# A change to a kernel

A Trainium2 kernel in Tile. Each change is traced through the code before it is run; then its result is given, and at the end why.

## The inputs

From the reference program:

~~~python
D_MODEL = 1024
BATCH = 1
SEQ = 2048
DEPTH = 1
D_MIX = D_MODEL
GLA_WIDTH = D_MIX // 2
GLA_HEADS = 4
GLA_DK = GLA_WIDTH // 2 // GLA_HEADS
GLA_DV = GLA_WIDTH // GLA_HEADS
GLA_RANK = 16
GLA_TAU = 16.0
GLA_CHUNK = 64
DSA_WIDTH = D_MIX - GLA_WIDTH
DSA_HEADS = 8
DSA_DH = DSA_WIDTH // DSA_HEADS
DSA_PATTERN = ((128, 1), (512, 4), (2048, 16))
DSA_BLOCK = 128
REL_BUCKETS = 32
REL_MAX_DIST = 2048
D_FF = 4 * D_MODEL
EPS = 1e-6
NEG = -1e30
IN_SPLITS = (
    GLA_HEADS * GLA_DK,
    GLA_HEADS * GLA_DK,
    GLA_WIDTH,
    GLA_WIDTH,
    GLA_RANK,
    DSA_WIDTH,
    DSA_WIDTH,
    DSA_WIDTH,
)
D_IN = sum(IN_SPLITS)
kernel_name = "hymba_gla_dilated_swa_block"
_drawn_inputs = setup_inputs
def setup_inputs(seed: int = 0) -> dict:
    key = jax.random.key(seed)
    ks = jax.random.split(key, 16)
    f32 = jnp.float32
    nrm = lambda k, shape, scale: jax.random.normal(k, shape, f32) * scale
    return {
        "x": jax.random.normal(ks[0], (BATCH, SEQ, D_MODEL), f32),
        "attn_norm_g": 1.0 + nrm(ks[1], (DEPTH, D_MODEL), 0.02),
        "w_in": nrm(ks[2], (DEPTH, D_MODEL, D_IN), D_MODEL ** -0.5),
        "gla_gate_w2": nrm(ks[3], (DEPTH, GLA_RANK, GLA_HEADS * GLA_DK), GLA_RANK ** -0.5),
        "gla_gate_b": nrm(ks[4], (DEPTH, GLA_HEADS * GLA_DK), 0.1),
        "gla_norm_g": 1.0 + nrm(ks[5], (DEPTH, GLA_WIDTH), 0.02),
        "rel_bias": nrm(ks[6], (REL_BUCKETS, DSA_HEADS), 0.1),
        "w_out": nrm(ks[7], (DEPTH, D_MIX, D_MODEL), D_MIX ** -0.5),
        "mlp_norm_g": 1.0 + nrm(ks[8], (DEPTH, D_MODEL), 0.02),
        "w_ff1": nrm(ks[9], (DEPTH, D_MODEL, D_FF), D_MODEL ** -0.5),
        "w_ff2": nrm(ks[10], (DEPTH, D_FF, D_MODEL), D_FF ** -0.5),
        "final_norm_g": 1.0 + nrm(ks[11], (D_MODEL,), 0.02),
    }
def setup_inputs(seed=0):
    import zlib
    import numpy as np
    out = dict(_drawn_inputs(seed))
    spreads = {}
    factors = {'attn_norm_g': 2.97,
     'gla_gate_b': 3.05,
     'gla_norm_g': 6.558,
     'rel_bias': 6.869,
     'mlp_norm_g': 10.689,
     'final_norm_g': 7.989}
    for name, (base, spread) in spreads.items():
        noise = np.random.default_rng([zlib.crc32(name.encode()), seed]).standard_normal(out[name].shape)
        drawn = base * np.exp(spread * noise) if base else spread * noise
        out[name] = __import__('jax').numpy.asarray(drawn.astype(out[name].dtype))
    for name, factor in factors.items():
        out[name] = (out[name] * factor).astype(out[name].dtype)
    return out
~~~

## The kernel

This version passes the check below. Parts that the changes do not touch are left out, as marked.

~~~python
import math
from contextlib import ExitStack
import numpy as np
import concourse.bass as bass
import concourse.tile as tile
from concourse import mybir
from concourse.masks import make_identity
F32 = mybir.dt.float32
FR = mybir.dt.float32r
I32 = mybir.dt.int32
AF = mybir.ActivationFunctionType
OP = mybir.AluOpType
AX = mybir.AxisListType
S = 2048
D = 1024
# ... lines 16 to 45 left out
t2 = a13 + a33
7 = a23 + t2
3 = a32 - t2
# ... lines 49 to 51 left out
t3 = a01 + a03
19 = t3 - 3
# ... lines 54 to 57 left out
SUMS = [line.split() for line in SUMS.splitlines()]
# ... lines 59 to 86 left out
def _product(line):
    left, right = line.split("|")
    sign, chained, *parts = left.split()
    read = lambda w: (w[0], int(w[1]), int(w[2]))
    return float(sign), chained == "c", [read(w) for w in parts], [read(w) for w in right.split()]
# ... lines 92 to 96 left out
def emit(tc, a, stop=99):
    nc = tc.nc
    V, A, G, T, SP = nc.vector, nc.scalar, nc.gpsimd, nc.tensor, nc.sync
    es = ExitStack()
    const = es.enter_context(tc.tile_pool(name="const", bufs=1))
    up = es.enter_context(tc.tile_pool(name="up", bufs=1))
    psum = es.enter_context(tc.tile_pool(name="psum", bufs=1, space=bass.MemoryType.PSUM))
    dram = es.enter_context(tc.tile_pool(name="dram", bufs=1, space=bass.MemoryType.DRAM))
    def ps(tag):
        return psum.tile([128, 512], F32, name="ps_" + tag, tag=tag, bufs=BANKS[tag])
    def slot(name, dt=F32, n=SLOT):
        return up.tile([128, SLOT], dt, name=name, tag="u", bufs=25)[:, :n]
    def view(t, shape):
        n = int(np.prod(shape))
        names = "abcd"[:len(shape)]
        return t[:, :n].rearrange(f"p ({' '.join(names)}) -> p {' '.join(names)}", **dict(zip(names, shape)))
    def bcast_row(ap, n):
        return bass.AP(tensor=ap.tensor, offset=ap.offset, ap=[[0, 128], [1, n]])
    def mm3(out, sh, sl, mh, ml, first, last, **kw):
        T.matmul(out, sh, mh, start=first, stop=False, **kw)
        T.matmul(out, sl, mh, start=False, stop=False, **kw)
        T.matmul(out, sh, ml, start=False, stop=last, **kw)
    def token_rows(ap, c, row, width=D):
        return bass.AP(tensor=ap.tensor, offset=ap.offset + c * 128 * row,
                       ap=[[row, 16], [16 * row, 8], [1, width]])
    A.preload_act_table_set("natural_log_exp_and_others")
    ident = const.tile([128, 128], F32, name="ident")
    make_identity(nc, ident)
    perm = const.tile([128, 128], F32, name="perm")
    G.memset(perm, 0.0)
    G.affine_select(out=perm, in_=perm, compare_op=OP.not_equal, fill=1.0, base=0, pattern=[[-1, 16], [-16, 8]],
# ... lines 128 to 143 left out
        A.activation(r, ssq, AF.Ln, bias=bias, scale=1.0 / width)
        A.activation(r, r, AF.Exp, scale=-0.5)
        return r
    def normed(src, dst, g):
        ss = stat()
        A.activation(dst, src, AF.Square, accum_out=ss)
        r = rstd_of(ss, D)
        V.scalar_tensor_tensor(dst, src, r, g, op0=OP.mult, op1=OP.mult)
    def split_transposed(src, dst, tags="cd"):
        for q in range(2):
            pv = view(ps(tags[q]), (4, 128))
            for k in range(4):
                T.transpose(pv[:, k, :], src[:, (4 * q + k) * 128:(4 * q + k + 1) * 128], ident)
            oh, ol = dst(q)
            A.activation(oh, pv, AF.Copy)
# ... lines 159 to 163 left out
    def T_at(m, c, b, cols=slice(0, 512)):
# ... lines 165 to 167 left out
        A.activation(e, e, AF.Exp, scale=-1.0)
        A.activation(e, e, AF.Ln, bias=1.0)
        V.scalar_tensor_tensor(e, p, 0.0, e, op0=OP.min, op1=OP.subtract)
    gqD = dram.tile([2, 128, S], F32, name="gqD")
    gkD = dram.tile([2, 128, S], F32, name="gkD")
    gvD = dram.tile([S, 512], F32, name="gvD")
    srD = dram.tile([S, 512], F32, name="srD")
    glD = dram.tile([S, 256], F32, name="glD")
    qD = [dram.tile([128, 2, S], F32, name=f"qD{p}") for p in range(4)]
    kD = [dram.tile([128, 2, S], F32, name=f"kD{p}") for p in range(4)]
    vD = dram.tile([S, 512], F32, name="vD")
    vN = dram.tile([S, 512], F32, name="vN")
# ... lines 180 to 186 stand in the diff
    x2 = a["x"].rearrange("o s d -> (o s) d")
    misc = slot("misc", FR)
    gB = misc[:, :D].bitcast(F32)
    w2b, w2raw = misc[:, D + 512:D + 768], misc[:50, D + 768:D + 1024]
    gTs = [misc[:, D + 768 + 128 * i:D + 896 + 128 * i] for i in range(2)]
    small = const.tile([128, 96], F32, name="small")
    lows = [misc[:, 2 * D:2 * D + 50], small[:, :50].bitcast(FR)]
    GP = 1056
    xp, bp, acc = slot("xp"), slot("bp"), [slot("acc") for _ in range(3)]
# ... lines 196 to 203 left out
    NG = len(groups)
    scales = {"dq": -0.125, "gq": 0.125}
    order, linked = (1, 2, 5, 6, 3, 7, 4), (1, 2, 6, 5, 7, 3, 4)
    chained = lambda g: groups[g % NG][2] == 128
    jobs = [(g, j) for g in range(2 * NG) for j in (linked if chained(g) else order)]
    swapped = [False, False]
    for g in range(2, 2 * NG):
        swapped.append(swapped[-1] == chained(g - 1))
    w_in = a["w_in"].rearrange("o (c p) n -> p (o c) n", p=128)
    raw_slots = [slot("wraw") for _ in range(2)]
    raws = [view(t, (2, 4, 264)) for t in raw_slots]
    combs = [slot("wcomb", FR) for _ in range(3)]
    TF = {j: [slot(f"tb{j}", FR) for _ in range(2 if j < 7 else 1)] for j in order}
    xt = slot("xt")
    TF[7].append(slot("wcomb", FR))
    TB = {j: [view(t, (4, 512)) for t in TF[j]] for j in order}
# ... lines 220 to 226 stand in the diff
            return raws[n][:, :, :, :w]
        return view(raw_slots[n][:, GP * (g % NG % 2):], (2, 4, 128))
    def load_w(g, n, k):
        if g < 2 * NG:
            _, c0, w = groups[g % NG]
            (SP if g < 2 or chained(g) else G).dma_start(raw_of(g, n)[:, k], w_in[:, 4 * k:4 * k + 4, c0 + n * w:c0 + n * w + w])
    def comb(at, w):
        t = view(combs[at % 3], (2, 4, max(w, 256)))
        return [t[:, q, :, :w] for q in range(2)]
    def prep(at):
# ... lines 237 to 239 left out
        kind, _, w = groups[g % NG]
        (a11, a12), (a21, a22) = [[raw_of(g, n)[:, k] for k in range(2)] for n in range(2)]
        hi, lo = comb(at, w)
        if chained(g):
            src = {1: a11, 2: a12, 6: a11, 5: a21, 7: a11, 3: a12, 4: a22}[j]
        else:
            src = {1: a11, 2: a12, 5: a21, 6: a21, 3: a12, 4: a22, 7: a21}[j]
        sc = scales.get(kind, 1.0)
        A.activation(hi, src, AF.Copy, scale=sc)
        if sc == 1.0:
            V.tensor_tensor(lo, src, hi.bitcast(F32), op=OP.subtract)
        else:
            V.scalar_tensor_tensor(lo, src, sc, hi.bitcast(F32), op0=OP.mult, op1=OP.subtract)
# ... lines 253 to 269 left out
    for g in range(2 * NG):
# ... lines 271 to 278 left out
        for j in order:
            FREE[g].setdefault(j, [])
    def gate(glow, t):
        gT, l = gTs[t % 2], lows[t % 2]
        hi = bass.AP(tensor=l.tensor, offset=l.offset, ap=[*l.ap[:1], [33, 2], [1, 16]])
        A.activation(hi, glow[:, None, :].to_broadcast([128, 2, 16]), AF.Copy)
        V.tensor_tensor(l[:, 17:33], glow, l[:, 0:16].bitcast(F32), op=OP.subtract)
        pt = ps("d")
        T.transpose(pt[:50, :128], l.bitcast(F32), ident)
        V.tensor_copy(gT[:50], pt[:50, :128])
        gated.append(t)
    def gate_product(t):
        gT = gTs[t % 2]
        pg = ps("d")[:, :256]
        T.matmul(pg, gT, w2b, start=True, stop=True)
# ... lines 294 to 301 left out
    def finish(g, n, k, i, q=None):
        kind, c0, w = groups[g % NG]
        tb = 2 * (g // NG) + k
        c = outputs(g)[2 * n + k]
        if w == 128:
            tk = slice(512 * tb, 512 * tb + 512)
            if kind in ("gq", "gk"):
                SP.dma_start((gqD if kind == "gq" else gkD)[n, :, tk], c[:, :512])
                return
            pr = (c0 - (DQ if kind == "dq" else DK)) // 128 + n
            lo, hi = c[:, :512], c[:, 512:1024].bitcast(FR)
            if q is None:
                q = lo
            elif kind == "dq":
                lo, hi = [by_rows(v) for v in (lo, hi)]
            A.activation(hi, q, AF.Copy)
            V.tensor_tensor(lo, q, hi.bitcast(F32), op=OP.subtract)
            SP.dma_start((qD if kind == "dq" else kD)[pr][:, :, tk], view(c, (2, 512)))
            return
        t = 4 * tb + i
        tk = slice(t * 128, t * 128 + 128)
        s = c[:, i * w:i * w + w]
        if kind == "gr":
            j = n * w
            m = min(w, 512 - j)
            if i == 3:
                G.dma_start(srD[512 * tb:512 * tb + 512, j:j + m].rearrange("(i p) n -> p i n", i=4),
# ... lines 329 to 339 left out
    def bank():
        banks[0] += 1
        return ps("acao"[banks[0] % 4])
    first_w = [[combs[1], TF[7][1]], [combs[0], combs[2]]]
    def prep_block(n, k):
        w = view(first_w[n][k], (2, 4, 256))
        split(w[:, 0], w[:, 1], raws[n][:, k, :, :256])
    def block(n, k, t):
# ... lines 348 to 350 left out
        q = held["first", n, t - e][:, 256 * e:256 * e + 256]
        B = TB[((1, 2), (4, 3))[t // 4][k]]
        W = view(first_w[n][k], (2, 4, 256))
        tk = slice(i * 128, i * 128 + 128)
        for c in range(4):
            mm3(q, B[0][:, c, tk], B[1][:, c, tk], W[:, 0, c], W[:, 1, c], k == c == 0, k == 1 and c == 3)
    def taken(n, t):
        i = t % 4
        A.activation(outputs(0)[2 * n + t // 4][:, 256 * i:256 * i + 512], held["first", n, t], AF.Copy)
        for m in (i, i + 1):
            finish(0, n, t // 4, m)
    def product(at, i):
        g, j = jobs[at]
        kind, _, w = groups[g % NG]
        two = w == 256
        e = i % 2 if two else 0
        root = {6: 1, 7: 1, 4: 1, 3: 5}.get(j, j) if chained(g) else j
        if e == 0 and root == j:
            held[j, i] = ps({1: "a", 2: "c", 5: "oc"[g % 2]}[j]) if chained(g) else bank()
        p = held[root, i - e]
        B, W = TB[j], comb(at, w)
        n = w
        if w == 128:
            n = 512
            for c in range(4):
                mm3(p, W[0][:, c], W[1][:, c], B[0][:, c], B[1][:, c], root == j and c == 0, c == 3,
                    skip_group_check=True)
        else:
            q = p[:, e * w:e * w + w]
            tk = slice(i * 128, i * 128 + 128)
            for c in range(4):
                mm3(q, B[0][:, c, tk], B[1][:, c, tk], W[0][:, c], W[1][:, c], c == 0, c == 3)
        def rest():
            if two and e == 0:
                return
            m = n * (1 + e)
            X, c11, c12, c21, c22 = [v[:, (i - e) * n:(i - e) * n + m] for v in (CX, *outputs(g))]
            q = p[:, :m]
            if kind == "dq":
                q, ix, i11, i12, i21, i22 = [v.rearrange(f"p (c {o}) -> p c r i", c=4, i=8) for v, o in
                                             ((q, "r i"), *((v, "i r") for v in (X, c11, c12, c21, c22)))]
            else:
                ix, i11, i12, i21, i22 = X, c11, c12, c21, c22
# ... lines 394 to 397 left out
            if chained(g):
                if j in (1, 6):
                    A.activation(ix, q, AF.Copy)
                elif j == 5:
                    A.activation(i22, q, AF.Copy)
                elif j == 4 and kind in ("dq", "dk"):
                    done((1, 0), q=q)
                elif j == 4:
                    A.activation(i21, q, AF.Copy)
# ... lines 407 to 411 left out
            elif j == 1:
                A.activation(ix, q, AF.Copy)
# ... lines 414 to 416 left out
            elif j == 5:
                A.activation(i22, q, AF.Copy)
# ... lines 419 to 435 left out
    def bias_rows():
        rb, oh, rbo = xp[:33, :8], view(xp[:33, 8:], (3, 384)), view(bp[:8], (3, 384))
# ... lines 438 to 440 left out
        yield
        V.tensor_scalar(rb[:32], rb[:32], -1.0, None, op0=OP.mult)
        for d in range(3):
            p = ps("d")
            T.matmul(p[:8, :384], rb, oh[:, d], start=True, stop=True)
            V.tensor_copy(rbo[:, d], p[:8, :384])
        SP.dma_start(rowD, rbo)
        yield
    def spread_bias(d, h):
        row = rowD[h:, d]
        tc.keep_in_program_order(
            SP.dma_start(rbD[d][h:h + 2].rearrange("h p n -> p h n"),
                         bass.AP(tensor=row.tensor, offset=row.offset, ap=[[0, 128], [3 * 384, 2], [1, 384]])))
    def split(hi, lo, src):
        A.activation(hi, src, AF.Copy)
        V.tensor_tensor(lo, src, hi.bitcast(F32), op=OP.subtract)
    def x_load(t, dst):
        SP.dma_start(dst, x2[t * 128:t * 128 + 128])
    X = {}
    def x_stat(t):
# ... lines 461 to 463 left out
        V.tensor_scalar(r, ss, 1.0 / D, EPS, op0=OP.mult, op1=OP.add)
        G.tensor_tensor(X[t], r, mhalf, op=OP.pow)
    def x_scale(t, cs=slice(0, D)):
        V.scalar_tensor_tensor(xs[t][:, cs], xs[t][:, cs], X[t], CX[:, cs], op0=OP.mult, op1=OP.mult)
    def transposed(xt, last=None, pin=False, by=ident):
        out = []
        for q in range(2):
            pv = view(ps("cd"[q]), (4, 128))
            for k in range(4):
                of = xt[:, (4 * q + k) * 128:(4 * q + k + 1) * 128]
                ins = T.transpose(pv[:, k, :], last if last is not None and 4 * q + k == 7 else of, by)
                if pin and q + k == 0:
                    tc.keep_in_program_order(ins)
            out.append(pv)
        return out
    def parts(j, i):
        return [v[:, :, i * 128:i * 128 + 128] for v in TB[j]]
    def kept(t, pv):
        for q in range(2):
            A.activation(view(xs[t][:, 512 * q:], (4, 128)), pv[q], AF.Copy)
    def first_half(t, pv):
        i = t % 4
        if t < 4:
            split(*parts(1, i), pv[0])
            split(*parts(2, i), pv[1])
            return
        t1, t2 = [view(xs[t][:, 512 * q:], (4, 128)) for q in range(2)]
        split(*parts(4, i), pv[0])
        split(*parts(3, i), pv[1])
        V.tensor_tensor(t1, pv[0], view(xs[i], (4, 128)), op=OP.subtract)
        V.tensor_tensor(t2, pv[1], t1, op=OP.subtract)
    def sum_parts(i):
        for q in range(2):
            split(*parts(5 + q, i), view(xs[i + 4][:, 512 * q:], (4, 128)))
    def sixth_sum(i):
        b21, t2 = [view(xs[k][:, 512:], (4, 128)) for k in (i, i + 4)]
        V.tensor_tensor(b21, b21, t2, op=OP.subtract)
# ... lines 501 to 515 stand in the diff
            yield
            for k in range(2):
                xt = xp[:, D * k:D * k + D]
                ss = stat()
                tc.keep_in_program_order(A.activation(bp[:, :D], xt, AF.Square, accum_out=ss))
                r = rstd_of(ss, D)
# ... lines 522 to 532 stand in the diff
                if j == 5:
# ... lines 534 to 540 stand in the diff
        if h == 0:
            tc.keep_in_program_order(ins)
    def load_head(h):
        pr, hh = divmod(h, 2)
        t = pairs[h] = [slot("qs", FR, S)]
        pin(SP.dma_start(t[0].bitcast(F32), qD[pr][64 * hh:64 * hh + 64].rearrange("r d s -> (r d) s")), h)
        yield
        for part in range(2):
            t.append(slot(f"k{part + 1}", FR, S))
            rows = kD[pr][64 * hh:64 * hh + 64, part]
            pin(SP.dma_start(t[-1].bitcast(F32), bass.AP(tensor=rows.tensor, offset=rows.offset,
                                                         ap=[[2 * S, 64], [0, 2], [1, S]])), h)
            yield
# ... lines 554 to 564 stand in the diff
    with tc.manual_schedule(engines={nc.tensor.engine, nc.vector.engine, nc.scalar.engine, nc.gpsimd.engine}):
        x_load(0, xs[0])
        g1, one = c11[:1, :D], c21[:1, :128]
        A.dma_start(g1, a["attn_norm_g"])
        V.memset(one, 1.0)
        load_w(0, 0, 0)
        x_load(1, xs[1])
        load_w(0, 0, 1)
# ... lines 573 to 579 left out
        gp = [ps("a") for _ in range(2)]
        for q in range(2):
            T.matmul(gp[q], one, g1[:, 512 * q:512 * q + 512], start=True, stop=True)
        V.tensor_copy(CX[:, :512], gp[0])
        x_scale(0, slice(0, 512))
        w = view(first_w[0][0], (2, 4, 256))
        A.activation(w[:, 0], raws[0][:, 0, :, :256], AF.Copy)
        A.activation(CX[:, 512:D], gp[1], AF.Copy)
        x_scale(0, slice(512, D))
        def low(ks):
            V.tensor_tensor(w[:, 1, ks], raws[0][:, 0, ks, :256], w[:, 0, ks].bitcast(F32), op=OP.subtract)
        low(slice(0, 2))
# ... lines 592 to 597 left out
        pv = turned(0)
        split(*parts(1, 0), pv[0])
        low(slice(2, 4))
        x_scale(1)
        split(*parts(2, 0), pv[1])
# ... lines 603 to 607 left out
        pv = turned(1)
# ... lines 609 to 614 left out
        pv = turned(2)
# ... lines 616 to 621 left out
        pv = turned(3)
# ... lines 623 to 639 left out
        pv = turned(4)
# ... lines 641 to 645 left out
        pv = turned(5)
# ... lines 647 to 650 left out
        pv = turned(6)
# ... lines 652 to 655 left out
        pv = turned(7)
# ... lines 657 to 672 left out
        for i in range(2):
            split(*parts(4, i), view(xs[i][:, 512:], (4, 128)))
            split(*parts(7, i), view(xs[i], (4, 128)))
        taken(1, 4)
        both(1, 6)
        split(*parts(4, 2), view(xs[2][:, 512:], (4, 128)))
        split(*parts(7, 2), view(xs[2], (4, 128)))
        both(1, 7)
        taken(1, 6)
        split(*parts(4, 3), view(xs[3][:, 512:], (4, 128)))
        split(*parts(7, 3), view(xs[3], (4, 128)))
# ... lines 684 to 687 left out
    for l in lows:
        A.activation(l[:, 16:50:33], pair, AF.Copy, scale=0.0, bias=1.0)
    for q in range(2):
        A.activation(w2b[:, 128 * q:128 * q + 128], ident, AF.Copy, scale=0.0)
    A.activation(w2b[:50], w2raw.bitcast(F32), AF.Copy)
    V.tensor_tensor(w2raw, w2raw.bitcast(F32), w2b[:50].bitcast(F32), op=OP.subtract)
    SP.dma_start(w2b[33:50].bitcast(F32), w2raw[33:].bitcast(F32))
    for gT in gTs:
        A.activation(gT, ident, AF.Copy, scale=0.0)
    wo = a["w_out"].rearrange("o (c p) n -> p (o c) n", p=128)
    wsD = {j: dram.tile([2, 128, 2, 2, 512], F32, name=f"wsD{j}") for j in (1, 12)}
    def split_wo():
        raw, pieces = view(slot("wsum"), (2, D)), view(slot("wsplit", FR), (2, 2, 512))
        for c in range(2):
            G.dma_start(raw[:, c], wo[:, c])
        yield
        for n in range(8):
            c, h = divmod(n, 2)
            p = pieces[:, h]
            r = raw[:, c % 2, 512 * h:512 * h + 512]
# ... lines 708 to 715 left out
    other, back, bias = second_half(), [], bias_rows()
    for at in range(7, len(jobs)):
        g = jobs[at][0]
        prep(at + 2)
        if at in (7 * NG - 7, 7 * NG - 6):
# ... lines 721 to 733 left out
        if at in OTHER:
# ... lines 735 to 742 left out
        if at in (len(jobs) - 13, len(jobs) - 10, len(jobs) - 9):
            next(heads)
        if at in (7 * NG + 3, 7 * NG + 5):
# ... lines 746 to 751 left out
    def load_v(pr, br, later=lambda n, f, *args: f(*args)):
# ... lines 753 to 755 left out
        src = vD[:, pr * 128:pr * 128 + 128]
# ... lines 757 to 766 left out
    def load_bias(d):
# ... lines 768 to 772 left out
        for h in range(8):
            base = rbD[d][h]
            dst = nb[2][:, h] if d == 2 else nb[3][:, h % 4]
# ... lines 776 to 784 left out
    def pack_q(h, br, part):
        if part == 0:
            packed[h, br] = slot("qp", FR, S)
        src, dst = pairs[h][0], packed[h, br]
        if br == 1:
            dst = dst[:, 512 * part:512 * part + 512].rearrange("e (r i) -> e i r", r=4)
            src = src[:, 512 * part:512 * part + 512].rearrange("e (i r) -> e i r", r=4)
        else:
            dst = dst.rearrange("e (r i) -> e r i", r=16)[:, 4 * part:4 * part + 4]
            src = src.rearrange("e (i r) -> e r i", r=16)[:, 4 * part:4 * part + 4]
# ... lines 795 to 847 left out
        def transpose(self):
            pb = ps("d")
            for i, (src, _, _, _, _) in enumerate(self.blocks):
                T.transpose(pb[:, i * 128:i * 128 + 128], src, ident)
                if i < len(self.blocks) - 1:
                    yield
            w = 128 * len(self.blocks)
            self.pt = work("pt")
            turn[0] ^= 1
            if turn[0]:
                A.activation(self.pt[:, :w], pb[:, :w], AF.Copy)
            else:
                V.tensor_copy(self.pt[:, :w], pb[:, :w])
            yield
# ... lines 862 to 874 left out
    def store_branch(pr, br, O, half=1):
        dst = boD[pr][br - 1]
# ... lines 877 to 888 left out
    def combine(pr, t0, n, loaded, X):
        ts = slice(t0, t0 + n)
        R = [outs[pr, 0][:, ts], *[r[:, t0 % 8:t0 % 8 + n] for r in loaded]]
        at = (small if t0 < 8 else gst["small"])[:, t0 // 4 % 2 * 48 if n == 4 else 0:]
        E, Z, M = view(at, (3, n, 2)), view(at[:, 6 * n:], (2, n, 2)), view(at[:, 10 * n:], (n, 2))
        nm = [r[:, :, 130:132] for r in R]
        den = [r[:, :, 0:130:129] for r in R]
        W = X if pr == 3 else G
        tc.keep_in_program_order(V.tensor_tensor(M, nm[0], nm[1], op=OP.min))
        V.tensor_tensor(M, M, nm[2], op=OP.min)
# ... lines 899 to 934 left out
    def gla_start():
# ... lines 936 to 939 left out
        G.memset(ua[:, :1792], 0.0)
# ... lines 941 to 960 left out
    def gla_load(t):
        if t < NT:
            tk = slice(t * 128, t * 128 + 128)
            SP.dma_start(gst["g"][t % 2], glD[tk])
            SP.dma_start(gst["gq"], gqD.rearrange("j p s -> p j s")[:, :, tk])
            SP.dma_start(gst["gk"], gkD.rearrange("j p s -> p j s")[:, :, tk])
    def gla_load_v(t):
        if t < NT:
            tk = slice(t * 128, t * 128 + 128)
            SP.dma_start(gst["gv"][t % 2], gvD[tk])
            SP.dma_start(gst["sr"][t % 2], srD[tk])
    def gla_decay(t):
        g, ep, em = gst["g"][t % 2], gst["ep"][t % 2], gst["em"][t % 2]
        pb = view(ps("o"), (2, 256))
        for j in range(2):
            T.matmul(pb[:, j, :130], g[:, j * 128:j * 128 + 128], gst["rT"], start=True, stop=True)
        A.activation(ep, pb[:, :, :130], AF.Exp)
        A.activation(em, pb[:, :, :128], AF.Exp, scale=-1.0)
        G.tensor_tensor(em, em, gst["gk"], op=OP.mult)
        for s in range(2):
            r = slice(64 * s, 64 * s + 64)
            G.tensor_tensor(gst["eq"][t % 2][r, :, s], ep[r, :, :128], gst["gq"][r], op=OP.mult)
        if t:
            G.tensor_tensor(gst["w"][t % 2], gst["ep"][1 - t % 2][:, :, 129], ep[:, :, 128], op=OP.mult)
    def gla_scores(t):
        em, pa = gst["em"][t % 2], view(ps("o"), (4, 128))
        for j in range(2):
            T.matmul(pa[:, 2 * j:2 * j + 2], em[:, j], gst["eq"][t % 2][:, j], start=True, stop=True)
        V.copy_predicated(gst["AT"], gst["cm"][:, None, :].to_broadcast([128, 4, 128]), pa)
    def gla_steps():
        gla_decay(0)
        yield
        gla_load(1)
        gla_scores(0)
        yield
        for t in range(NT):
# ... lines 997 to 1000 left out
            if more:
                gla_decay(t + 1)
                yield
            st, at, eq, em = gst["SS"], gst["AT"], gst["eq"][t % 2], gst["em"][t % 2]
            gv, sr, o, ss = gst["gv"][t % 2], gst["sr"][t % 2], gst["o"][t % 2], gst["ss"][t % 2]
            po = view(ps("o"), (2, 256))
            for j in range(2):
                for s in range(2):
                    h, oh = 2 * j + s, po[:, j, s * 128:s * 128 + 128]
                    T.matmul(oh, eq[:, j, s], st[:, j], start=True, stop=False)
                    T.matmul(oh, at[:, h], gv[:, h * 128:h * 128 + 128], start=False, stop=True)
            A.activation(o.rearrange("p (j s) e -> p j (s e)", s=2), po, AF.Copy)
# ... lines 1013 to 1016 left out
            yield
            if more:
                kn = gst["kn"]
                pk = view(ps("o"), (2, 128))
                for j in range(2):
                    T.transpose(pk[:, j], em[:, j], ident)
                A.activation(kn, pk, AF.Copy)
                gla_load(t + 2)
                gla_load_v(t + 1)
                yield
# ... lines 1027 to 1029 left out
            A.activation(lr, lr, AF.Copy, scale=-0.5)
            G.tensor_tensor(o, o, view(sr, (4, 128)), op=OP.mult)
            for h in range(4):
                A.activation(sg[:, h * 128:h * 128 + 128], sg[:, h * 128:h * 128 + 128], AF.Exp, bias=lr[:, h:h + 1])
            yield
            V.tensor_tensor(o, o, view(sg, (4, 128)), op=OP.mult)
            issue_later(4, token_rows(mixD, t, D, width=512), o.rearrange("p h e -> p (h e)"))
            if more:
                pi, w = view(ps("o"), (2, 256)), gst["w"][1 - t % 2]
                for j in range(2):
                    T.matmul(pi[:, j], kn[:, j], gv[:, j * 256:j * 256 + 256], start=True, stop=True)
                for s in range(2):
                    r = slice(64 * s, 64 * s + 64)
                    V.tensor_tensor(st[r], st[r], pi[r, :, s * 128:s * 128 + 128], op=OP.add)
                for j in range(2):
                    A.activation(st[:, j], st[:, j], AF.Copy, scale=w[:, j:j + 1])
                yield
# ... lines 1047 to 1059 left out
    def load_wo(c):
        if isinstance(c, tuple):
            load_parts(*c)
        else:
            raw = slot("woraw")[:, :D]
            SP.dma_start(raw, wo[:, c])
            w = WO[c - 4] = view(slot("wo", FR), (2, D))
            split(w[:, 0], w[:, 1], raw)
    wtD = dram.tile([4, 128, 2 * D], F32, name="wtD")
    def sum_wo(c):
        raw = slot("wtsum")
        for k in range(2):
            SP.dma_start(raw[:, D * k:D * k + D], wo[:, c + 4 * k])
        yield
        A.activation(raw[:, :D], raw[:, :D], AF.Copy, scale=gn[:, c:c + 1])
        yield
        b11, b12, b21, b22 = [raw[:, 512 * k:512 * k + 512] for k in range(4)]
        for n, (dst, x, y) in enumerate(((b12, b12, b11), (b22, b22, b12), (b21, b21, b22), (b11, b22, b11))):
            G.tensor_tensor(dst, x, y, op=OP.subtract)
            if n < 3:
                yield
        issue_later(4, wtD[c], raw[:, :2 * D])
        yield
# ... lines 1083 to 1089 stand in the diff
    for part in range(4):
        pack_q(0, 2, part)
    ring["pes"], ring["pts"] = view(slot("pe"), (4, 512)), view(slot("pt"), (4, 512))
    vs = {}
    for d in (2, 1, 0):
        load_bias(d)
        vs[0, d] = load_v(0, d)
        if d == 2:
            gla_start()
    def alternate(*streams):
        streams = list(streams)
        while streams:
            for x in list(streams):
                if next(x, streams) is streams:
# ... lines 1104 to 1119 left out
    got, running = {}, {}
    def combine_at(pr, t0, n, at, steps):
        if at is not None:
            at_unit(at + AHEAD, lambda: got.update({(pr, t0 // 8): combine_load(pr, t0 // 8)}))
        def step():
            if (pr, t0) not in running:
                running[pr, t0] = combine(pr, t0, n, got[pr, t0 // 8], V if pr == 3 and t0 % 8 else G)
# ... lines 1127 to 1129 left out
    for pr in range(4):
# ... lines 1131 to 1133 left out
        for hh, br in seq:
# ... lines 1135 to 1141 left out
            if br == 2 and first:
# ... lines 1143 to 1145 left out
                if hh == 0:
                    for half in range(2):
                        combine_at(pr - 1, 8 * half, 8, first - 2 + 7 * half, [first + 4 + 7 * half + n for n in range(8)])
# ... lines 1149 to 1166 left out
        tr, pv, sc = iter(()), iter(()), iter(())
# ... lines 1168 to 1190 left out
    for _ in gla:
        pass
    for k in range(NU + LAG + AHEAD, max(plan) + 1):
        for f, *args in plan.get(k, ()):
            f(*args)
    issue(NU + 99)
    if stop <= 2:
        es.close()
# ... lines 1199 to 1222 stand in the diff
        t2, t4, t3 = [view(v, (4, 128)) for v in (x[:, 0, :512], x[:, 0, 512:], x[:, 1, :512])]
        V.tensor_tensor(b12, b12, b11, op=OP.subtract)
        V.tensor_tensor(t2, b22, b12, op=OP.subtract)
        V.tensor_tensor(t4, b21, t2, op=OP.subtract)
        V.tensor_tensor(t3, t2, b11, op=OP.subtract)
        store_T(t, (5, b12), (6, t2), (4, t4), (7, t3))
    turns = [0]
    def token_pieces(half, first, pace):
        parts_at = {}
        for n in range(14):
            parts_at.setdefault(first + n * pace // 100, []).append(n)
# ... lines 1234 to 1240 stand in the diff
                    rb.append(slot("rb"))
                for n in range(4):
                    load(n)
            for n in parts_at.get(at, ()):
                j = order[n // 2]
# ... lines 1246 to 1253 stand in the diff
    mxs, xhs = {}, {}
    def load_mix(p):
        if p < 8:
            u = mxs[p] = view(slot("mx"), (2, D))
            for e in range(2):
                t = tiles[2 * p + e]
                to = D - 128 if t < 8 else D
                for cs in (slice(0, 512), slice(512, to)) if p == 0 else (slice(0, to),):
                    SP.dma_start(u[:, e, cs], mixD[t * 128:t * 128 + 128, cs])
    def load_x(p, pin=False):
        if p < 8:
            u = xhs[p] = view(slot("xh"), (2, D))
            for e in range(2):
                t = tiles[2 * p + e]
                ins = SP.dma_start(u[:, e], x2[t * 128:t * 128 + 128])
                if pin:
                    tc.keep_in_program_order(ins)
    def mix_block(p, e, q, tag):
        t = tiles[2 * p + e]
        pv = view(ps(tag), (4, 128))
        for k in range(4):
            of = mxs[p][:, e, (4 * q + k) * 128:(4 * q + k + 1) * 128]
            T.transpose(pv[:, k], outs[3, 0][:, t, 1:129] if t < 8 and 4 * q + k == 7 else of, ident)
        return pv
    w1 = a["w_ff1"].rearrange("o (c p) n -> p (o c) n", p=128)
    NP = FF // 256
    order = (1, 2, 6, 5, 7, 3, 4)
    apart = [(g, j) for g in range(2) for j in order]
# ... lines 1282 to 1284 left out
    def load_w1(g, halves=(0, 1)):
        if g < 2 * NP:
# ... lines 1287 to 1289 left out
            for k in halves:
                G.dma_start(raw1[g % 2][:, 4 * k:4 * k + 4], w1[:, 4 * k:4 * k + 4, g0:g0 + 256])
    def prep1(at):
# ... lines 1293 to 1298 left out
        split(c[:, 0], c[:, 1], {1: a11, 2: a12, 6: a11, 5: a21, 7: a11, 3: a12, 4: a22}[j])
# ... lines 1300 to 1308 left out
    def bank():
        tags.append(tags.pop(0))
        return ps(tags[-1])
    xs1, ring1, even, odd, sums1, banks = [], [], [], [], [], {}
    def act_block(name, cs):
        i, k = int(name[1]), int(name[2])
        t, lo = divmod(i, 2)
        return cs[k % 2][:, 2 * (k // 2) + t, 256 * lo:256 * lo + 256]
    def act_sums(half, q, cs, which):
# ... lines 1318 to 1320 left out
        for name, _, x, op, y in which:
            at = MADE.index(int(name)) if name[0] != "t" else None
            value = lambda v: (act_block(v, cs) if v[0] == "a" else temps[:, int(v[1])] if v[0] == "t"
                               else outs_[:, MADE.index(int(v)) % 8])
            dst = temps[:, int(name[1])] if at is None else outs_[:, at % 8]
            V.tensor_tensor(dst, value(x), value(y), op=OP.add if op == "+" else OP.subtract)
            if at is not None and at % 2:
                SP.dma_start(actD[at - 1:at + 1, :, q, half].rearrange("r p s -> p r s"), outs_[:, at % 8 - 1:at % 8 + 1])
            yield
    def product1(at):
        g, j = jobs1[at]
        half, gh = divmod(g, NP)
# ... lines 1333 to 1335 left out
        cs = even if par == 0 else odd
        if len(cs) < (2, 1)[par]:
            cs.append(view(slot("acc1"), (4, 512)))
        C4 = cs[q % len(cs)]
        X = xs1[0][:, 512 * par:512 * par + 512]
# ... lines 1341 to 1345 left out
        B, W = TB[j], combs0[at % 4]
        for c in range(4):
            mm3(p, W[:, 0, c], W[:, 1, c], B[0][:, c], B[1][:, c], c == 0 and j in (1, 2, 5), c == 3,
                skip_group_check=True)
# ... lines 1350 to 1352 left out
        def single(n):
            for r, name in SINGLE.items():
                if int(name[2]) % 2 == par and 2 * (int(name[2]) // 2) + int(name[1]) // 2 == n:
                    SP.dma_start(actD[AT[r], :, q, half], act_block(name, both))
        if j in (1, 6, 5):
            A.activation(c22 if j == 5 else X, p, AF.Copy)
# ... lines 1359 to 1366 left out
        elif j == 3:
# ... lines 1368 to 1370 left out
            if par:
                sums1.append(act_sums(half, q, both, SUMS[EARLY:LATE]))
        else:
# ... lines 1374 to 1376 left out
            sums1.append(act_sums(half, q, both, SUMS[LATE:] if par else SUMS[:EARLY]))
# ... lines 1378 to 1381 left out
    order = (1, 2, 6, 5, 7, 3, 4)
    combs0, raw0, held0 = [], [], {}
    def raw_block(p, e, q):
        if p < 8:
            if not raw0:
                raw0.append(view(slot("ar"), (4, 4, 128)))
            A.activation(raw0[0][:, 2 * e + q], mix_block(p, e, q, "c"), AF.Copy)
    def prep0(g):
# ... lines 1390 to 1395 left out
        j, c = order[g % 7], combs0[g % 4]
        split(c[:, 0], c[:, 1], {1: a11, 2: a12, 6: a11, 5: a21, 7: a11, 3: a12, 4: a22}[j])
# ... lines 1398 to 1423 left out
        V.tensor_tensor(x, b, x, op=OP.add)
# ... lines 1425 to 1433 left out
    for at in range(4):
# ... lines 1435 to 1439 left out
        if at in (0, 2):
# ... lines 1441 to 1453 left out
        parts_ = 2 if at < 2 else 1
# ... lines 1455 to 1546 left out
    def output(C, row, i, late=None, last=False):
        scr = fin["scr"][:, 512 * (i % 2):512 * (i % 2) + 512]
# ... lines 1549 to 1587 left out
    def taken(ph, i, p):
        done = [k for k, n in done_at.items() if ph == (n if n > NPH - 4 else n + 1)]
        late = {k: m for _, k, m in PRODUCTS[ph][3] if k in done} if ph == NPH - 1 else {}
        half, block = divmod(i, 2)
# ... lines 1592 to 1606 left out
    def mm2(p, n, c, i, first):
        l, r = comb_a[n % 3], comb_b[n % 3]
        tk = slice(i * 128, i * 128 + 128)
        mm3(p, l[:, 0, c, tk], l[:, 1, c, tk], r[:, 0, c], r[:, 1, c], first and n % 4 == 0 and c == 0,
            n % 4 == 3 and c == 1, skip_group_check=True)
    for at in range(len(jobs1)):
# ... lines 1613 to 1615 left out
        if at in (1, 2, 4):
# ... lines 1617 to 1703 left out
~~~

## The check

Each version is built for the chip and then run in the instruction-level simulator with its race detector on. The run must end, and the outputs must be finite and agree with the reference within bounds. A version can fail by a data race, a semaphore race, a deadlock, NaN or inf, wrong values, a read of memory that it has not written, or a refusal by the build. The simulator fills memory that was never written with NaN and refuses most reads of bytes that still belong to an earlier tile. Tile gives a tile its slot at its first write; tiles of one tag take their slots in the order in which the code first writes them, while other ready work may be reordered; a deadlock over slots is found when the kernel is built.

## Change 1, to the kernel above

~~~diff
--- before.py
+++ after.py
@@ -180,7 +180,7 @@
     boD = [[dram.tile([S, 132], F32, name=f"boD{p}_{b}") for b in range(2)] for p in range(4)]
     mixD = dram.tile([S, D], F32, name="mixD")
     hD = dram.tile([S, D], F32, name="hD")
-    hTD = dram.tile([2, 7, 128, 4, 512], F32, name="hTD")
+    hTD = dram.tile([2, 7, 4, 128, 512], F32, name="hTD")
     actD = dram.tile([NPH, 128, 8, 2, 256], F32, name="actD")
     rowD = dram.tile([8, 3, 384], F32, name="rowD")
     rbD = [dram.tile([8, 128, 384], F32, name=f"rbD{d}") for d in range(3)]
@@ -220,7 +220,7 @@
     xs = [t[:, D * q:D * q + D] for t in (xp, bp) for q in range(2)] + [c22[:, :D], last[:, :D]]
     xs += [xt[:, D * q:D * q + D] for q in range(2)]
     gD, wD = dram.tile([1, D], F32, name="gD"), dram.tile([17, 256], F32, name="wD")
-    nTD = dram.tile([7, 128, 4, 512], F32, name="nTD")
+    nTD = dram.tile([7, 4, 128, 512], F32, name="nTD")
     def raw_of(g, n):
         w = groups[g % NG][2]
         if w > 128:
@@ -501,15 +501,23 @@
     def last_sums(i):
         b11, t2 = view(xs[i], (4, 128)), view(xs[i + 4][:, 512:], (4, 128))
         V.tensor_tensor(b11, t2, b11, op=OP.subtract)
-    def turn_blocks(dst, src):
-        dst = dst.rearrange("p (c t) -> p c t", t=128)
-        src = src.rearrange("p (c g t) -> p c g t", g=4, t=32)
-        for q in range(4):
-            for g in range(4):
-                SP.dma_start(dst[32 * g:32 * g + 32, :, 32 * q:32 * q + 32], src[32 * q:32 * q + 32, :, g])
+    def squares(dst, src):
+        V.transpose(dst.rearrange("p (g c t) -> p g c t", g=4, t=32), src.rearrange("p (c g t) -> p g c t", g=4, t=32))
+    def both_halves(v):
+        return [v.rearrange("p (g k n) -> p k g n", g=4, k=2)[:, k] for k in range(2)]
+    def load_turned(dst, src, n):
+        for g in range(4):
+            at = bass.AP(tensor=src.tensor, offset=src.offset + 128 * g + n * 8 * 32 * 512,
+                         ap=[[512, 32], [32 * 512, 8], [1, 128]])
+            (SP, G)[g % 2].dma_start(view(dst[32 * g:32 * g + 32], (8, 128)), at)
+    def split_turned(parts_, src, n, pin=False):
+        hi, lo = [v[:, :2048].rearrange("p (c b t) -> p b c t", c=4, t=32)[:, 8 * n:8 * n + 8] for v in parts_]
+        r = view(src, (8, 4, 32))
+        ins = A.activation(hi, r, AF.Copy)
+        if pin:
+            tc.keep_in_program_order(ins)
+        V.tensor_tensor(lo, r, hi.bitcast(F32), op=OP.subtract)
     def second_half():
-        whole = slice(0, 2 * D)
-        b = [view(xp[:, 512 * q:], (4, 128)) for q in range(4)]
         for i in range(4):
             for k in range(2):
                 SP.dma_start(xp[:, D * k:D * k + D], token_rows(x2, 8 + 4 * k + i, D))
@@ -522,11 +530,10 @@
                 V.scalar_tensor_tensor(xt, xt, r, gB, op0=OP.mult, op1=OP.mult)
             yield
             for k in range(2):
-                V.transpose(bp[:, D * k:D * k + D], xp[:, D * k:D * k + D])
-            turn_blocks(xp[:, whole], bp[:, whole])
-            yield
-            yield
-            (b11, b21, b12, b22), (t2, t4, t3) = b, [view(bp[:, 512 * q:], (4, 128)) for q in range(3)]
+                squares(bp[:, D * k:D * k + D], xp[:, D * k:D * k + D])
+                yield
+            (b11, b21), (b12, b22) = both_halves(bp[:, :D]), both_halves(bp[:, D:2 * D])
+            t2, t4, t3 = [view(xp[:, 512 * q:], (4, 128)) for q in range(3)]
             V.tensor_tensor(b12, b12, b11, op=OP.subtract)
             V.tensor_tensor(t2, b22, b12, op=OP.subtract)
             for j, v in ((2, b21), (1, b11), (5, b12), (6, t2), (3, b22), (4, t4), (7, t3)):
@@ -534,7 +541,7 @@
                     yield
                     V.tensor_tensor(t4, b21, t2, op=OP.subtract)
                     V.tensor_tensor(t3, t2, b11, op=OP.subtract)
-                SP.dma_start(nTD[j - 1][:, :, i * 128:i * 128 + 128], v)
+                SP.dma_start(view(nTD[j - 1, i], (4, 128)), v)
             yield
     pairs, outs = {}, {}
     def pin(ins, h):
@@ -554,11 +561,9 @@
     def reload(n):
         j, cs = order[n // 2], slice(1024 * (n % 2), 1024 * (n % 2) + 1024)
         t = (xp, bp)[n // 2 % 2][:, cs]
-        SP.dma_start(t, nTD[j - 1].rearrange("p c s -> p (c s)")[:, cs])
+        load_turned(t, nTD[j - 1], n % 2)
         def rest():
-            hi, lo = [v[:, cs] for v in TF[j]]
-            tc.keep_in_program_order(A.activation(hi, t, AF.Copy))
-            V.tensor_tensor(lo, t, hi.bitcast(F32), op=OP.subtract)
+            split_turned(TF[j], t, n % 2, True)
             if n + 4 < 14:
                 back.append(reload(n + 4))
         return rest
@@ -1083,7 +1088,7 @@
     def mix_wo(c):
         raw = slot("wtraw")
         for k in range(2):
-            SP.dma_start(raw[:, D * k:D * k + D], wtD[c, :, D * k:D * k + D])
+            (G if c else SP).dma_start(raw[:, D * k:D * k + D], wtD[c, :, D * k:D * k + D])
         for k, j in ((1, 5), (3, 6), (2, 4), (0, 7)):
             split(*block_view(j, c), raw[:, 512 * k:512 * k + 512])
     list(heads)
@@ -1199,24 +1204,20 @@
         return
     gs, bb = slot("gs"), slot("bb")
     gM, scr = gs[:, :D], gs[:, D:2 * D]
-    hb4 = [view(bb[:, 512 * q:], (4, 128)) for q in range(4)]
+    hb4 = [v for k in range(2) for v in both_halves(bb[:, D * k:D * k + D])]
     rb, TF, TB = [], {}, {}
     norms = []
     def store_T(t, *which):
         half, i = t // HT, t % 4
         for j, q in which:
-            SP.dma_start(hTD[half, j - 1][:, :, i * 128:i * 128 + 128], hb4[q] if isinstance(q, int) else q)
+            SP.dma_start(view(hTD[half, j - 1, i], (4, 128)), hb4[q] if isinstance(q, int) else q)
     def norm_row(h, t):
         ss = stat()
         A.activation(scr, h, AF.Square, accum_out=ss)
         r = rstd_of(ss, D)
-        V.scalar_tensor_tensor(h, h, r, gM, op0=OP.mult, op1=OP.mult)
+        V.scalar_tensor_tensor(scr, h, r, gM, op0=OP.mult, op1=OP.mult)
         k = t % HT // 4
-        for q in range(2):
-            pv = view(ps("c"), (4, 128))
-            for c in range(4):
-                T.transpose(pv[:, c], h[:, (4 * q + c) * 128:(4 * q + c + 1) * 128], ident)
-            A.activation(hb4[2 * k + q], pv, AF.Copy)
+        squares(bb[:, D * k:D * k + D], scr)
         store_T(t, *(((1, 0), (2, 1)) if k == 0 else ((3, 3),)))
     def norm_sums(t, x):
         b11, b21, b12, b22 = hb4
@@ -1234,7 +1235,7 @@
         piece = lambda n: rb[n // 2 % 2][:, 1024 * (n % 2):1024 * (n % 2) + 1024]
         def load(n):
             if n < 14:
-                SP.dma_start(piece(n), hTD[half, order[n // 2] - 1][:, 2 * (n % 2):2 * (n % 2) + 2].rearrange("p c s -> p (c s)"))
+                load_turned(piece(n), hTD[half, order[n // 2] - 1], n % 2)
         def step(at):
             if at == first - 4:
                 while len(rb) < 2:
@@ -1246,8 +1247,7 @@
                 if j not in TF:
                     TF[j] = [slot(f"hb{j}", FR) for _ in range(2)]
                     TB[j] = [view(v, (4, 512)) for v in TF[j]]
-                cs = slice(1024 * (n % 2), 1024 * (n % 2) + 1024)
-                split(*[v[:, cs] for v in TF[j]], piece(n))
+                split_turned(TF[j], piece(n), n % 2)
                 load(n + 4)
         return step
     tiles = [8 * half + i + 4 * k for half in range(2) for i in range(4) for k in range(2)]
~~~

### Trace

1. The diff, in order.
- `hTD` becomes `[2, 7, 4, 128, 512]` and `nTD` `[7, 4, 128, 512]`; element counts are unchanged.
- `turn_blocks` (16 SP DMAs per call) goes. New helpers are `squares` (one Vector transpose), `both_halves`, `load_turned` (4 DMAs on SP and G) and `split_turned`.
- `second_half`: the transposes go xp -> bp, the operands are strided halves of bp, and the temporaries move to xp. Stores go to `nTD[j - 1, i]`.
- `reload` uses `load_turned` and `split_turned`.
- `mix_wo`: DMAs for c > 0 go to G.
- `hb4`, `store_T` and `norm_row` use bb with `squares`; the ps("c") transposes go. `token_pieces` loads and splits in the new layout.

2. DRAM sizes. Old `nTD`: 7*128*4*512; new: 7*4*128*512, equal. `nTD[j - 1, i]` is [128, 512], and `view(..., (4, 128))` gives [128, 4, 128], the same shape as the operands `both_halves` returns. For bp[:, :1024], `(g k n)` with g=4, k=2 gives n=128, so half k covers columns 256*g' + 128*k + n. The shapes close.

3. What layout must bp hold? This is worked backwards from the reader. `load_turned(dst, src, n)` for g writes partitions 32g..32g+31 from offset 128*g + n*131072, pattern [[512, 32], [16384, 8], [1, 128]]. So dst[32g+r, b, m] = DRAM row 32*(8n+b)+r, column 128g+m. The last element for n=1, g=3 is 131072 + 384 + 31*512 + 7*16384 + 127 = 262143, the last of 4*128*512. No access leaves the tensor.

4. `split_turned` reads that as (8, 4, 32) = (b, c', t). It writes `hi` through `(c b t) -> p b c t`, c=4, t=32, hence 16 values of b, of which 8n..8n+7 are taken. Column = 512*c' + 32*(8n+b) + t. The products read `B[0][:, c, tk]`, with feature 128*c+partition on the partitions and tokens on the columns. So column 128g + 32c' + t of a stored row 32q+r must be feature 128c' + 32g + r at token 32q+t. With `both_halves`, bp column 256g + 32c + t must therefore hold block (c, g) of the source, c = 0..7. bp has to be g-major.

5. Does `squares` write g-major? The line is `V.transpose(dst.rearrange("p (g c t) -> p g c t", g=4, t=32), src.rearrange("p (c g t) -> p c g t", g=4, t=32))`. On the destination the right side names the axes in the same order as the left: strides 256, 32, 1 with counts 4, 8, 32. Its traversal is columns 0..1023 in order. On the source, read in the order of its left side, c=8, g=4, t=32 have strides 128, 32, 1: also columns 0..1023 in order. Neither view permutes anything; only the labels differ, on this reading.

6. First trips by hand, on this reading. The Trainium skill ("VectorE: DVE Perf Modes") says this transpose handles independent 32x32 blocks, so block number k of the read stream goes to block k of the write stream.
- k=0: source (c=0, g=0), destination columns 0..31, as needed.
- k=1: on this reading, source columns 32..63 (c=0, g=1). The destination is columns 32..63, which the readers take as g=0, c=1. Feature 32+r is treated as feature 128+r.
- k=4: source (c=1, g=0) at destination columns 128..159, which the readers take as g=0, c=4, thus the second half of the features.
- k=31: source (3 of g, 7 of c), destination the same block, as needed.
The required destination of (c, g) is block 8g+c; on this reading the written one is block 4c+g. They agree only for 7g = 3c: (0,0) and (7,3).

7. Does a later stage undo this? The old path read `src` by `[..., :, g]` in `turn_blocks`, an explicit selection of g. That block is gone. Steps 3 and 4 show load and split assume g-major and contain no second c/g exchange. Could the weights be permuted to match? `load_w` still reads `w_in[:, 4*k:4*k+4, ...]` with row c*128+p, unchanged. The feature order of activations and weights then disagrees for tokens 1024..2047 in the input projection. `norm_row` calls the same `squares` into bb, so the MLP has it for both halves of the tokens.

8. Would shapes be refused? Read as in step 5, the views are [128, 4, 8, 32] and [128, 8, 4, 32], unequal per dimension, equal in count (1024). The Trainium skill does not say whether the builder demands equal shapes for a transpose. The operands are float32 in SBUF, both start at partition 0, and the block sizes are multiples of 32. A refusal remains possible but no printed line shows one.

9. Overwrites. In `second_half`, t2, t4 and t3 lie in xp[:, :1536] and are written after both `squares` read xp on the same Vector engine; Tile adds the data waits. The next trip's loads of xp follow the stores of t2, t4, t3 as tracked accesses, and the Square scratch in bp[:, :D] follows the b11/b21 stores likewise. Yields per trip from the scaling to the sums: previously one after scaling and two after turning; now one and then one in each of two passes of k, again three. The pacing is the same.

10. `norm_row` writes `scr` rather than h. `scr` first takes the Square result and is then overwritten by the scaled row, Scalar before Vector, a tracked dependency; `squares` reads it next. `hb4` is (k=0 halves, k=1 halves) = b11, b21, b12, b22, matching the unpacking in `norm_sums`. All bb bytes are written at k=0 and k=1 before the sums.

11. DMA on G: `load_turned` and `mix_wo` move float32 to float32 without cast. The Trainium skill ("DMA: Bandwidth & Descriptors") says partitions come from dim 0 only on the SBUF side; each `load_turned` destination is 32 partitions in dim 0, with the row walks on the DRAM side. That is legal. Stores complete before loads through the tracked DRAM tiles, and `src.offset` with `src.tensor` keeps the tile identified, so no race is visible. `G if c else SP` only changes the issuer.

12. Weighing. On step 5's reading the two transposing views traverse both tiles linearly, so 30 of 32 feature blocks sit where the readers expect other ones. The numbers stay finite: every byte is written and only permuted. The RMS statistics come from the untransposed rows and stay right. With random weights a permuted contraction gives unrelated outputs, far outside any bound. The one earlier failure that could pre-empt this is a build check on the shapes, which is possible and not shown. The forecast is finite wrong values.

Verdict before the run: it gives wrong values (chance of passing: 10 in 100).

### Result

The version passed the check. It also gave the right result on a Trainium2 chip.

## Why change 1 passed

A near version was refused by the build:

~~~text
AssertionError: matmul: the stationary operand (lhsT) lowers to [[2112, 128], [128, 4], [1, 32]], which must be a [K, M] pattern with exactly one free dimension (got 3 dims including the partition dim); slice or rearrange lhsT so its free dims merge (the compiler back end: "RHS AP can only have one free dimension")
  line 1699, in build: emit(tc, aps, stop)
  line 728, in emit: product(at, i)()
  line 386, in product: mm3(q, B[0](c, i), B[1](c, i), W[0][:, c], W[1][:, c], c == 0, c == 3)
  line 116, in mm3: T.matmul(out, sh, mh, start=first, stop=False, **kw)
~~~

From that version to this one (the hunks that bear on the fault; 8 others are left out):

~~~diff
--- before.py
+++ after.py
@@ -360,10 +360,4 @@
         for m in (i, i + 1):
             finish(0, n, t // 4, m)
-    def moving(v, half):
-        if half:
-            v = v[:, :2048].rearrange("p (b c t) -> p c b t", c=4, t=32)
-            return lambda c, i=None: v[:, c] if i is None else v[:, c, 4 * i:4 * i + 4]
-        v = view(v, (4, 512))
-        return lambda c, i=None: v[:, c] if i is None else v[:, c, 128 * i:128 * i + 128]
     def product(at, i):
         g, j = jobs[at]
@@ -375,14 +369,16 @@
             held[j, i] = ps({1: "a", 2: "c", 5: "oc"[g % 2]}[j]) if chained(g) else bank()
         p = held[root, i - e]
-        B, W = [moving(v, g // NG) for v in TF[j]], comb(at, w)
+        B, W = TB[j], comb(at, w)
         n = w
         if w == 128:
             n = 512
             for c in range(4):
-                mm3(p, W[0][:, c], W[1][:, c], B[0](c), B[1](c), root == j and c == 0, c == 3, skip_group_check=True)
+                mm3(p, W[0][:, c], W[1][:, c], B[0][:, c], B[1][:, c], root == j and c == 0, c == 3,
+                    skip_group_check=True)
         else:
             q = p[:, e * w:e * w + w]
+            tk = slice(i * 128, i * 128 + 128)
             for c in range(4):
-                mm3(q, B[0](c, i), B[1](c, i), W[0][:, c], W[1][:, c], c == 0, c == 3)
+                mm3(q, B[0][:, c, tk], B[1][:, c, tk], W[0][:, c], W[1][:, c], c == 0, c == 3)
         def rest():
             if two and e == 0:
@@ -506,6 +502,21 @@
         b11, t2 = view(xs[i], (4, 128)), view(xs[i + 4][:, 512:], (4, 128))
         V.tensor_tensor(b11, t2, b11, op=OP.subtract)
+    def squares(dst, src):
+        V.transpose(dst.rearrange("p (g c t) -> p g c t", g=4, t=32), src.rearrange("p (c g t) -> p g c t", g=4, t=32))
+    def both_halves(v):
+        return [v.rearrange("p (g k n) -> p k g n", g=4, k=2)[:, k] for k in range(2)]
+    def load_turned(dst, src, n):
+        for g in range(4):
+            at = bass.AP(tensor=src.tensor, offset=src.offset + 128 * g + n * 8 * 32 * 512,
+                         ap=[[512, 32], [32 * 512, 8], [1, 128]])
+            (SP, G)[g % 2].dma_start(view(dst[32 * g:32 * g + 32], (8, 128)), at)
+    def split_turned(parts_, src, n, pin=False):
+        hi, lo = [v[:, :2048].rearrange("p (c b t) -> p b c t", c=4, t=32)[:, 8 * n:8 * n + 8] for v in parts_]
+        r = view(src, (8, 4, 32))
+        ins = A.activation(hi, r, AF.Copy)
+        if pin:
+            tc.keep_in_program_order(ins)
+        V.tensor_tensor(lo, r, hi.bitcast(F32), op=OP.subtract)
     def second_half():
-        halves = lambda v: [v.rearrange("p (q k n) -> p k q n", q=4, k=2)[:, k] for k in range(2)]
         for i in range(4):
             for k in range(2):
@@ -520,11 +531,8 @@
             yield
             for k in range(2):
-                cs = slice(D * k, D * k + D)
-                V.transpose(bp[:, cs].rearrange("p (g c t) -> p g c t", g=4, t=32), squares(xp[:, cs]))
-                turn_blocks(xp[:, cs], bp[:, cs])
-            yield
-            yield
-            (b11, b21), (b12, b22) = halves(xp[:, :D]), halves(xp[:, D:2 * D])
-            t2, t4, t3 = [view(bp[:, 512 * q:], (4, 128)) for q in range(3)]
+                squares(bp[:, D * k:D * k + D], xp[:, D * k:D * k + D])
+                yield
+            (b11, b21), (b12, b22) = both_halves(bp[:, :D]), both_halves(bp[:, D:2 * D])
+            t2, t4, t3 = [view(xp[:, 512 * q:], (4, 128)) for q in range(3)]
             V.tensor_tensor(b12, b12, b11, op=OP.subtract)
             V.tensor_tensor(t2, b22, b12, op=OP.subtract)
@@ -559,9 +562,7 @@
         j, cs = order[n // 2], slice(1024 * (n % 2), 1024 * (n % 2) + 1024)
         t = (xp, bp)[n // 2 % 2][:, cs]
-        SP.dma_start(t, nTD[j - 1].rearrange("p c s -> p (c s)")[:, cs])
+        load_turned(t, nTD[j - 1], n % 2)
         def rest():
-            hi, lo = [v[:, cs] for v in TF[j]]
-            tc.keep_in_program_order(A.activation(hi, t, AF.Copy))
-            V.tensor_tensor(lo, t, hi.bitcast(F32), op=OP.subtract)
+            split_turned(TF[j], t, n % 2, True)
             if n + 4 < 14:
                 back.append(reload(n + 4))
~~~

The weak place is the layout that the matmuls read. The message gives the rule: `lhsT` must be "a [K, M] pattern with exactly one free dimension". In the near version `moving` read each operand tile of the second half of the tokens as `(b c t)` and passed `v[:, c, 4 * i:4 * i + 4]`. This is four runs of 32 tokens, 128 elements apart, printed as `[[2112, 128], [128, 4], [1, 32]]`.

Here `split_turned` writes through `"p (c b t) -> p b c t"`. Column 512c + 32b + t makes the 128 tokens of `B[0][:, c, tk]` contiguous, so the free dims merge. The Activation and Vector writes absorb the stride instead. `load_turned` supplies that view: partition 32g + r, block b, 128 contiguous elements. The last offset for n=1, g=3 is 262143, inside the tensor.

The readers need block (c, g) of the source at block 8g + c of `bp`. `squares` gives `V.transpose` a source view `"p (c g t) -> p g c t"`: it is `[128, 4, 8, 32]` like the destination, with strides 32, 128, 1. So block number 8g + c of the read stream is block (c, g) of the source. The swap is in the code; that block number k of the read stream goes to block k of the write stream is inferred from the result, since the values pass with unpermuted weights.

The trace in hindsight. Steps 5 and 6 went wrong. Step 5 said "Neither view permutes anything; only the labels differ", but the source's view puts g before c. Step 6 credited the VectorE page with "block number k of the read stream goes to block k of the write stream". That page says only that 32x32 blocks are transposed independently; it gives no block order for multi-dimensional operands. The count of 30 misplaced blocks is sound arithmetic on step 5's reading of the source, and the printed `-> p g c t` refutes that reading. Steps 7 and 12 carried it on: step 7 concluded that the feature order of activations and weights "then disagrees" and that the MLP has the same fault, and step 12 forecast finite wrong values. Both conclusions are false, although step 7 was right that no later stage exchanges c and g and that the weights are not permuted.

The printed clue was the source's rearrange, `(c g t) -> p g c t`; its middle dims are 4, 8, not the 8, 4 of step 8. It was not taken as the way the swap is expressed, although steps 3 and 4 had shown that all readers need g-major blocks. The exact instruction order remained unproved, so near certainty of wrong values was unwarranted.

No step tested the stationary operand's free dimensions. Step 4 quoted `B[0][:, c, tk]` without noting that `(c b t)` keeps it to one.

To carry over. When a 32x32 block layout feeds a matmul, lower the stationary slice and check that its free dims merge into one. Where a multi-dimensional Vector transpose takes rearranged views, read the order of the axes on the right side of each rearrange, and their strides, before assuming a linear walk over the columns.
